# A change to a kernel

A Trainium2 kernel in raw Bass. Each change is traced through the code before it is run; then its result is given, and at the end why.

## The inputs

From the reference program:

~~~python
D_MODEL = 2048
BATCH = 1
SEQ = 256
DEPTH = 2
DEC_BATCH = 8
DEC_SEQ = 1
PAST_LEN = 2048
PAGE_SIZE = 128
N_EVEN = (DEPTH + 1) // 2
N_ODD = DEPTH // 2
HEAD_DIM = 128
H_A = D_MODEL // (2 * HEAD_DIM)
DK_A = HEAD_DIM
DV_A = HEAD_DIM
H_B = D_MODEL // (2 * HEAD_DIM)
DH_B = HEAD_DIM
MOBA_BLOCK = 256
MOBA_TOPK = 3
MOBA_QCHUNK = 16
ROT_DIM = DH_B // 4
ROPE_THETA = 500000.0
H_C = 8
DK_C = D_MODEL // H_C
DV_C = D_MODEL // H_C
RET_THETA = 10000.0
SCAN_CHUNK = 64
D_FF = 256 * ((8 * D_MODEL // 3 + 255) // 256)
CONV_W = 3
EPS = 1e-6
A_W = H_A * DK_A
B_W = H_B * DH_B
EVEN_IN = 4 * A_W + 3 * B_W
ODD_IN = 2 * H_C * DK_C + 2 * H_C * DV_C
PAGES_PER_BLOCK = MOBA_BLOCK // PAGE_SIZE
kernel_name = 'hgrn2_moba_retention_convffn_step'
_drawn_inputs = setup_inputs
def setup_inputs(seed: int = 0) -> dict:
    key = jax.random.key(seed)
    ks = jax.random.split(key, 24)
    f32 = jnp.float32
    n_pages = PAST_LEN // PAGE_SIZE
    used = DEC_BATCH * n_pages
    n_pool = used + max(1, used // 4)
    def nrm(k, shape, s):
        return jax.random.normal(k, shape, f32) * s
    perm = jax.random.permutation(ks[0], n_pool)
    page_table = perm[:used].reshape(DEC_BATCH, n_pages).astype(jnp.int32)
    return {
        'x_prompt': nrm(ks[1], (BATCH, SEQ, D_MODEL), 1.0),
        'x_sample': nrm(ks[2], (DEC_BATCH, DEC_SEQ, D_MODEL), 1.0),
        'cache_k': nrm(ks[3], (N_EVEN, n_pool, PAGE_SIZE, H_B, DH_B), 1.0),
        'cache_v': nrm(ks[4], (N_EVEN, n_pool, PAGE_SIZE, H_B, DH_B), 1.0),
        'page_table': page_table,
        'state_hgrn': nrm(ks[5], (N_EVEN, DEC_BATCH, H_A, DK_A, DV_A), 0.5),
        'state_ret': nrm(ks[6], (N_ODD, DEC_BATCH, H_C, DK_C, DV_C), 1.0),
        'state_conv': nrm(ks[7], (DEPTH, DEC_BATCH, CONV_W - 1, D_FF), 1.0),
        'norm_mix': 1.0 + nrm(ks[8], (DEPTH, D_MODEL), 0.05),
        'norm_ffn': 1.0 + nrm(ks[9], (DEPTH, D_MODEL), 0.05),
        'norm_final': 1.0 + nrm(ks[10], (D_MODEL,), 0.05),
        'w_in_even': nrm(ks[11], (N_EVEN, D_MODEL, EVEN_IN), D_MODEL ** -0.5),
        'w_out_even': nrm(ks[12], (N_EVEN, A_W + B_W, D_MODEL), (A_W + B_W) ** -0.5),
        'gn_hgrn': 1.0 + nrm(ks[13], (N_EVEN, A_W), 0.05),
        'lb_hgrn': nrm(ks[14], (N_EVEN, A_W), 0.5),
        'w_in_odd': nrm(ks[15], (N_ODD, D_MODEL, ODD_IN), D_MODEL ** -0.5),
        'w_out_odd': nrm(ks[16], (N_ODD, H_C * DV_C, D_MODEL), (H_C * DV_C) ** -0.5),
        'gn_ret': 1.0 + nrm(ks[17], (N_ODD, H_C * DV_C), 0.05),
        'w_ffn_in': nrm(ks[18], (DEPTH, D_MODEL, 2 * D_FF), D_MODEL ** -0.5),
        'conv_w': nrm(ks[19], (DEPTH, CONV_W, D_FF), CONV_W ** -0.5),
        'conv_b': nrm(ks[20], (DEPTH, D_FF), 0.01),
        'w_ffn_out': nrm(ks[21], (DEPTH, D_FF, D_MODEL), D_FF ** -0.5),
    }
def setup_inputs(seed=0):
    import zlib
    import numpy as np
    out = dict(_drawn_inputs(seed))
    spreads = {}
    factors = {'conv_b': 7.269}
    for name, (base, spread) in spreads.items():
        noise = np.random.default_rng([zlib.crc32(name.encode()), seed]).standard_normal(out[name].shape)
        drawn = base * np.exp(spread * noise) if base else spread * noise
        out[name] = jnp.asarray(drawn.astype(out[name].dtype))
    for name, factor in factors.items():
        out[name] = (out[name] * factor).astype(out[name].dtype)
    return out
~~~

## The kernel

This version passes the check below. Parts that the changes do not touch are left out, as marked.

~~~python
from contextlib import ExitStack
import numpy as np
import concourse.bass as bass
from concourse import mybir
F32 = mybir.dt.float32
F32R = mybir.dt.float32r
I32 = mybir.dt.int32
ALU = mybir.AluOpType
ACT = mybir.ActivationFunctionType
AX_X = mybir.AxisListType.X
P = 128
SEQ, DEC = 256, 8
TOK = SEQ + DEC
# ... lines 14 to 16 left out
HEADS = 8
PAGES = 16
PAGE = 128
BLOCKS = 8
TOPK = 3
# ... lines 22 to 28 left out
BIG = 1e30
CHUNKS = (16, 16, 12)
PAD = 2
VSLOTS = 7
WHOLE = (1, 5)
# ... lines 34 to 36 left out
V_GNH = 5 * MT
# ... lines 38 to 44 stand in the diff
ZO = ZH * HEADS
ZQKV = Z_G
SLOT = ((1, Z_Q), (1, Z_Q + 1), (1, Z_K), (1, Z_K + 1), (0, Z_G), (0, Z_G + 1), (1, Z_V), (1, Z_V + 1))
class Steps:
    def __init__(self, sem, names):
        self.sem, self.names, self.K = sem, list(names), len(names)
        self.index = {n: k + 1 for k, n in enumerate(self.names)}
        assert len(self.index) == self.K
        self.next = 0
    def start(self, engine):
        engine.sem_inc(self.sem, 1)
    def one(self, name):
        assert self.names[self.next % self.K] == name, (self.names[self.next % self.K], name)
        self.next += 1
        return 1
    def at(self, name, turn=0):
        return turn * self.K + (1 + self.index[name])
    def before(self, turn):
        return turn * self.K + 1
class Phase:
    def __init__(self, kind, weights, first, tiles, ktu, src, t0):
        self.kind, self.w, self.first, self.n, self.ktu, self.src, self.t0 = kind, weights, first, tiles, ktu, src, t0
# ... lines 67 to 69 left out
def hybrid_step(nc, x_in, vecs, conv_state, w_even_in, w_even_out, w_odd_in, w_odd_out, w_f0_in, w_f0_o0, w_f0_o1,
# ... lines 71 to 74 left out
    with ctx:
        def sb(name, shape, dt=F32, stack=ctx):
            return stack.enter_context(nc.sbuf_tensor(name, shape, dt))
        def sem(name):
            return ctx.enter_context(nc.semaphore(name))
# ... lines 80 to 91 left out
        with ExitStack() as part:
# ... lines 93 to 97 left out
            blk = sb("blk", [P, 2 * P], F32, part)
            mx2 = sb("mx2", [P, 2], F32, part)
            nmx = sb("nmx", [P, 2], F32, part)
# ... lines 101 to 109 stand in the diff
        vec = sb("vec", [P, V_ALL])
        with ExitStack() as part:
            v_spare0 = sb("v_spare0", [P, HEADS * P], F32, part)
# ... lines 113 to 119 left out
        ones = sb("ones", [P, P])
        ident = sb("ident", [P, P])
        with ExitStack() as part:
            def se(name, shape, dt=F32):
                return sb(name, shape, dt, part)
            ze = se("ze", [P, ZE, TOK])
            S = se("S", [P, DEC, PAGES, HEADS])
            cau = se("cau", [P, 384])
            with ExitStack() as sub:
                v_spare1 = sb("v_spare1", [P, HEADS * P], F32, sub)
            ropeb = se("ropeb", [32, 2, TOK])
            rt = se("rt", [32, 2, TOK])
            perm = se("perm", [32, 32])
# ... lines 133 to 135 left out
            own = se("own", [P, DEC, HEADS])
            po = se("po", [P, DEC, HEADS])
            qk = se("qk", [P, HEADS, DEC])
            mxt = se("mxt", [P, DEC, HEADS])
            mxa = se("mxa", [P, DEC, HEADS])
            mx64 = se("mx64", [64, 1])
# ... lines 142 to 148 stand in the diff
                kring = sb("kring", [P, 4, HEADS * P], F32, sub)
# ... lines 150 to 219 left out
        st = [ctx.enter_context(nc.psum_tensor(f"stream{n}", [P, 512], F32)) for n in range(2)]
# ... lines 221 to 225 left out
        E_IN = add("z_even", w_even_in, 0, ZE, 4, hA)
# ... lines 227 to 249 left out
        hi_done, lo_done, unit_used, tile_free = sem("hi_done"), sem("lo_done"), sem("unit_used"), sem("tile_free")
# ... lines 251 to 262 left out
        RV = Steps(sem("rope_vector"), ["cos", "sin", "add"])
        q8_turned, q8_saved, q_picked, q_spread, q_copied = sem("q8_turned"), sem("q8_saved"), sem("q_picked"), sem("q_spread"), sem("q_copied")
        pt_landed = sem("pt_landed")
        k_landed = [sem(f"k_landed{n}") for n in range(4)]
        k_used, s_saved = sem("k_used"), sem("s_saved")
        kv_stored = sem("kv_stored")
# ... lines 269 to 271 left out
        GV = Steps(sem("hgrn_gates_vector"),
                   ["ls", "mxf", "cum", "c", "dk"] + [f"d{l}{s}" for l in range(LEVELS) for s in "lr"] + ["qe"])
        GA = Steps(sem("hgrn_gates_scalar"), ["abs", "exp", "ln", "ka", "fg", "dke", "levels"])
        gates_squashed = sem("gates_squashed")
        HV = Steps(sem("hgrn_vector"),
                   ["qdec", "vm", "qm"] + [f"{w}{c}" for c in range(2) for w in ("pra", "prb", "fold_a", "fold_b", "att")] + [ "s1", "s2", "s3", "s4"] + [f"sn{b}" for b in range(DEC)] + ["var", "n1", "n2", "rstd", "og", "gated", "o_lo"])
        HA = Steps(sem("hgrn_scalar"),
                   ["v_rows", "k_rows", "kv8", "ebl", "eb", "so8", "o_p", "o_s", "square", "lnv", "rough", "o_hi"])
# ... lines 280 to 294 stand in the diff
                   + ["att", "k0", "k1", "qm", "vm", "s0_0", "s0_1", "s0_2", "s0_3", "s1_0", "s1_1", "s1_2", "s1_3",
                      "mean", "oc", "var", "n1", "n2", "rstd", "og", "gated", "o_lo"])
        QA = Steps(sem("ret_scalar"), ["v_rows", "kv0", "kv1", "kv2", "kv3", "o_p", "sfin", "ro0", "ro1", "ro2", "ro3", "o_s", "square", "silu", "lnv", "rough", "o_hi"])
        QP = Steps(sem("ret_tensor"), ["v_turned", "att", "k_turned", "t8", "o", "sfin", "kv0_0", "kv0_1", "kv0_2", "kv0_3",
# ... lines 299 to 301 left out
        XV, NFA = Steps(sem("final_sum"), ["sum"]), sem("final_square")
        consts = [(ident[:, :], c_ident), (eye8[:, :], c_eye8), (eye[:, :, :], c_eye), (cau[:, :], c_causal),
# ... lines 304 to 310 stand in the diff
            return vec[:, bass.ds(t, 1)]
        def v_slot(n):
            n = n % VSLOTS
# ... lines 314 to 317 left out
        def _(sp):
# ... lines 319 to 330 left out
                    sp.wait_ge(HP.sem, HP.at("so", h))
# ... lines 332 to 343 left out
            def load_pair(p, i, at=None):
                for half in range(4):
                    n = p.ktu * P
                    row = (i * 2 + p.first if at is None else at) + half // 2
                    if not (isinstance(i, int) and p is phases[0] and i == 0):
                        row = row if isinstance(i, int) else sp.snap(row)
                        sp.wait_ge(lo_done, i * 8 + (p.u0 + 2 * half + 2 - SLOTS))
                        if p is E_OUT and isinstance(i, int):
                            raw_released(half)
                    src = p.w[bass.ds(row, 1), half % 2, :, :].rearrange("o p (s n) -> p (o s) n", s=2)
                    sp.dma_start(raw[:, 2 * half:2 * half + 2, 0:n], src).then_inc(raw_landed[half], 16)
            for p in phases:
# ... lines 356 to 360 left out
                if p is O_IN:
                    for i in range(ZQKV // 2):
                        load_pair(p, i)
                    with sp.Fori(0, HEADS - 1) as h:
# ... lines 365 to 370 stand in the diff
            for c in range(4):
                sp.wait_ge(y_ready, 4 * c + 4)
                sp.dma_start(y_out[:, 4 * c:4 * c + 4, :], x[:, 4 * c:4 * c + 4, :]).then_inc(y_stored, 16)
            sp.wait_ge(y_stored, 64)
        @block.tensor
        def _(pe):
            mm, tr = nc.tensor.matmul, nc.tensor.transpose
            for steps in (BP, HP, SP_, QP):
                steps.start(pe)
            def stream_tile(p, i, j, last_k=None, whole=False, between={}):
                bank = st[j][:, 0:TOK]
                if not (isinstance(i, int) and p.t0 + 2 * i + j < 2):
                    pe.wait_ge(tile_free, 2 * i + (p.t0 + j - 1))
                for k in range(4):
                    pe.wait_ge(lo_done, 8 * i + (p.u0 + 4 * j + k + 1))
                    for q in range(p.ktu):
                        kt, c = k * p.ktu + q, slice(q * P, (q + 1) * P)
                        hi, lo = whi[:, 4 * j + k, c], wlo[:, 4 * j + k, c]
                        first, last = kt == 0, kt == 4 * p.ktu - 1
                        if p is E_IN and isinstance(i, int) and i == 0 and j == 0:
                            pe.wait_ge(first_lo, kt + 1)
                        if last_k is not None and last:
                            pe.wait_ge(NV.sem, NV.at("lo", MT * last_k - 1))
                        if whole:
                            ins = mm(bank, wgain[:, 4 * j + k, c], x[:, kt, :], start=first, stop=last)
                            continue
                        mm(bank, hi, p.src[0][:, kt, :], start=first, stop=False)
                        mm(bank, hi, p.src[1][:, kt, :], start=False, stop=False)
                        ins = mm(bank, lo, p.src[0][:, kt, :], start=False, stop=last)
                    ins.then_inc(unit_used, 1)
                    if k in between:
                        between[k]()
# ... lines 403 to 420 left out
            def swap_halves(t):
                pe.wait_ge(tile_free, t + 1)
                if t >= 4:
                    pe.wait_ge(RV.sem, RV.at("sin", t - 4))
                mm(m[t % 4][0:32, 0:TOK], perm[:, :], ze[0:32, t, :], start=True, stop=True).then_inc(RP, 1)
# ... lines 426 to 448 left out
            def value_pages(b, first, last):
                if first == 0:
                    pe.wait_ge(pb_ready, b + 1)
                    if b:
                        pe.wait_ge(om_ready, 4 * b)
                for g in range(first, last):
                    n = PAGES * b + g
                    pe.wait_ge(v_landed[n % VSLOTS], 16 * (n // VSLOTS + 1))
                    for j in range(4):
                        ins = mm(st[0][32 * j:32 * j + 8, 0:2 * P], Pb[:, g * HEADS:(g + 1) * HEADS], v_slot(n)[:, j * 2 * P:(j + 1) * 2 * P],
                                 start=(g == 0), stop=(g == PAGES - 1), tile_position=(0, 32 * j))
                    ins.then_inc(v_used, 1)
            def value_columns(b):
# ... lines 462 to 464 left out
                for h in range(HEADS):
                    ins = mm(m[5][:, SEQ + h:SEQ + h + 1], om[:, h * P:(h + 1) * P], ones[32:40, 0:1], start=(h == 0), stop=(h == HEADS - 1),
                             skip_group_check=True)
# ... lines 468 to 474 stand in the diff
                ins.then_inc(HP.sem, HP.one("v_turned"))
# ... lines 476 to 481 left out
                tr(m[5][0:8, P:2 * P], ze[:, Z_IA + h, SEQ:TOK], ident[:, :]).then_inc(HP.sem, HP.one("t8"))
                pe.wait_ge(GV.sem, GV.before(h + 1))
                for c, banks in enumerate(((0, 1), (3, 4))):
                    for l in range(LEVELS + 1):
                        s = slice(c * P, (c + 1) * P)
                        k_, q_ = (EL[:, l, s], QE[:, l, s]) if l < LEVELS else (ka[par][:, s], ze[:, Z_QA + h, s])
# ... lines 488 to 495 stand in the diff
                    r = slice((c % 2) * CHUNK, (c % 2 + 1) * CHUNK)
                    ins = mm(m[4 - c % 2][:, (c // 2) * P:(c // 2 + 1) * P], hk[r, c // 2, :], hv[r, c // 2, :], start=(c < 2),
# ... lines 498 to 511 left out
                value_pages(h, 10, 12)
                pe.wait_ge(HV.sem, HV.at(f"sn{DEC - 1}", h))
                for b in range(DEC):
                    ins = mm(m[3][0:8, 0:P], qm[:, b, :], S0[:, b, :], start=(b == 0), stop=(b == DEC - 1))
                ins.then_inc(HP.sem, HP.one("so"))
                attention_weights(h)
                pe.wait_ge(HA.sem, HA.at("so8", h))
                mm(m[4][:, 0:8], so8[:, :], ident[0:8, 0:8], start=True, stop=True).then_inc(HP.sem, HP.one("so_turned"))
                value_pages(h, 12, 16)
                pe.wait_ge(HA.sem, HA.at("square", h))
                mm(m[0][:, 0:TOK], ones[:, :], t1[:, :], start=True, stop=True).then_inc(HP.sem, HP.one("ssum"))
                attention_out(h)
                value_columns(h)
            def retention_stage(h, par, stage):
# ... lines 526 to 573 left out
                    sample_out(1).then_inc(QP.sem, QP.one("so"))
                elif stage == 5:
                    pe.wait_ge(QA.sem, QA.at("ro3", h))
                    for e in range(2):
                        ins = mm(m[0][:, e * 8:(e + 1) * 8], ro4[:, e * P:(e + 1) * P], eye4[:, :], start=(e == 0), stop=(e == 1),
                                 skip_group_check=True)
# ... lines 580 to 621 left out
            stream_tile(E_IN, 1, 0, between={1: lambda: swap_halves(0)})
            for t in range(3, HEADS):
# ... lines 624 to 656 stand in the diff
# ... lines 657 to 659 left out
            pe.wait_ge(TV.sem, TV.before(1))
# ... lines 661 to 703 left out
        def _(act):
# ... lines 705 to 786 left out
            def hgrn_gates(h, piece):
                par = h % 2
                if piece == 0:
                    act.wait_ge(GV.sem, GV.before(h))
                    A(g1[:, :], ze[:, Z_FA + h, :], ACT.Abs).then_inc(GA.sem, GA.one("abs"))
                    act.wait_ge(GA.sem, GA.at("abs", h))
                    A(g2[:, :], g1[:, :], ACT.Exp, scale=-1.0).then_inc(GA.sem, GA.one("exp"))
                    act.wait_ge(GA.sem, GA.at("exp", h))
                    A(g1[:, :], g2[:, :], ACT.Ln, bias=1.0).then_inc(GA.sem, GA.one("ln"))
                elif piece == 1:
                    act.wait_ge(GV.sem, GV.at("mxf", h))
                    A(ka[par][:, :], g2[:, :], ACT.Exp, scale=-1.0).then_inc(GA.sem, GA.one("ka"))
                    A(fg[par][:, :], lsg[:, SEQ:TOK], ACT.Exp).then_inc(GA.sem, GA.one("fg"))
                else:
                    act.wait_ge(GV.sem, GV.at("dk", h))
                    A(kd[par][:, :], kd[par][:, :], ACT.Exp).then_inc(GA.sem, GA.one("dke"))
                    act.wait_ge(GV.sem, GV.at(f"d{LEVELS - 1}r", h))
                    A(EL[:, :, :], EL[:, :, :], ACT.Exp).then_inc(GA.sem, GA.one("levels"))
            def take_weights(b):
                if b:
                    act.wait_ge(v_used, PAGES * b)
                A(Pb[:, :], S[:, b, :, :].rearrange("p g h -> p (g h)"), ACT.Copy).then_inc(pb_ready, 1)
            def hgrn_head(h):
                par, more = h % 2, h + 1 < HEADS
                act.wait_ge(HP.sem, HP.at("k_turned", h))
                A(hv[:, :, :], m[2][:, 0:SEQ].rearrange("p (s e) -> p s e", s=2), ACT.Copy).then_inc(HA.sem, HA.one("v_rows"))
                A(hk[:, :, :], m[2][:, SEQ:2 * SEQ].rearrange("p (s e) -> p s e", s=2), ACT.Copy).then_inc(HA.sem, HA.one("k_rows"))
                act.wait_ge(HP.sem, HP.at("t8", h))
                A(kv8[:, :], m[5][0:8, 0:2 * P], ACT.Copy).then_inc(HA.sem, HA.one("kv8"))
# ... lines 816 to 823 left out
                act.wait_ge(HP.sem, HP.at("so", h))
# ... lines 825 to 874 left out
                    act.wait_ge(QP.sem, QP.at("so", h))
# ... lines 876 to 931 left out
            for b in range(DEC - 1):
# ... lines 933 to 938 stand in the diff
                            hi_tile(E_IN, b * 3 + (5 + c), j)
                copy_query(b + 1)
# ... lines 941 to 968 stand in the diff
# ... lines 969 to 1015 left out
        def _(dve):
# ... lines 1017 to 1036 left out
                    .then_inc(NV.sem, NV.one("lo"))
                dve.wait_ge(NA.sem, t * 2 + NA.at("square", MT * (n - 1)))
                dve.wait_ge(NV.sem, t * 2 + NV.at("lo", MT * (n - 1)))
                v.tensor_tensor(acc[:, :], acc[:, :], sq[:, :], ALU.add).then_inc(NV.sem, NV.one("sum"))
# ... lines 1041 to 1068 left out
                        v.tensor_tensor(acc[:, :], acc[:, :], sq[:, :], ALU.add).then_inc(XV.sem, XV.one("sum"))
# ... lines 1070 to 1121 left out
            def rope(t):
                z_ = ze[0:32, t, :]
                dve.wait_ge(RP, t + 1)
                dve.wait_ge(RV.sem, RV.before(t))
                v.tensor_tensor(rt[:, 0, :], z_, ropeb[:, 0, :], ALU.mult).then_inc(RV.sem, RV.one("cos"))
                v.tensor_tensor(rt[:, 1, :], m[t % 4][0:32, 0:TOK], ropeb[:, 1, :], ALU.mult).then_inc(RV.sem, RV.one("sin"))
                dve.wait_ge(RV.sem, RV.at("sin", t))
                v.tensor_tensor(z_, rt[:, 0, :], rt[:, 1, :], ALU.add).then_inc(RV.sem, RV.one("add"))
            def score_page(b, g):
                dve.wait_ge(k_landed[g % 4], 64 * b + 16 * (g // 4 + 1))
                for h in range(HEADS):
                    kk = kring[:, g % 4, h * P:(h + 1) * P]
                    ins = v.tensor_tensor_reduce(kk, kk, qbc[:, b % 2, h * P:(h + 1) * P], 1.0, 0.0, ALU.mult, ALU.add,
                                                 Sb[:, g, h:h + 1])
                ins.then_inc(k_used, 1)
            def save_scores(b):
                dve.wait_ge(k_used, PAGES * (b + 1))
                v.tensor_copy(S[:, bass.ds(b, 1), :, :].rearrange("p o g h -> p (o g h)"),
                              Sb[:, :, :].rearrange("p g h -> p (g h)")).then_inc(s_saved, 1)
                dve.wait_ge(s_saved, b + 1)
            def attention_softmax(h):
                dve.wait_ge(BP.sem, BP.at("scores", h))
                v.tensor_tensor(sm[:, :], st[1][:, 0:384], cau[:, :], ALU.add).then_inc(BV.sem, BV.one("masked"))
                dve.wait_ge(BV.sem, BV.at("masked", h))
                for k, (a, b) in enumerate(((0, P), (P, 384))):
                    v.tensor_reduce(mx2[:, k:k + 1], sm[:, a:b], AX_X, ALU.max).then_inc(BV.sem, BV.one(f"max{k}"))
# ... lines 1148 to 1159 left out
            def hgrn_gates(h, piece):
# ... lines 1161 to 1190 left out
            def hgrn_head(h):
# ... lines 1192 to 1198 left out
                for c, (b0, b1) in enumerate(((m[0], m[1]), (m[3], m[4]))):
# ... lines 1200 to 1209 left out
                    v.tensor_tensor(pr[:, 0:2, :], pr[:, 0:2, :], pr[:, 2:4, :], ALU.add).then_inc(HV.sem, HV.one(f"fold_b{c}"))
# ... lines 1211 to 1216 stand in the diff
                dve.wait_ge(HP.sem, HP.at("U", h))
# ... lines 1218 to 1229 left out
                        .then_inc(HV.sem, HV.one(f"sn{b}"))
                attention_scale(h)
# ... lines 1232 to 1237 stand in the diff
                    v.tensor_tensor(om[:, j * 2 * P:(j + 1) * 2 * P], st[0][32 * j:32 * j + 8, 0:2 * P], blk[32 * j:32 * j + 8, :], ALU.mult)\
# ... lines 1239 to 1249 left out
                v.tensor_tensor(t2[:, :], t1[:, :], ze[:, Z_GA + h, :], ALU.mult).then_inc(HV.sem, HV.one("gated"))
                attention_out(h)
# ... lines 1252 to 1315 stand in the diff
                    for w, first, dst, s in (("q", z + Z_Q, qr, 1.0), ("k", z + Z_K, kr, RK ** -0.5)):
                        x1, x2 = zo[:, first, :], zo[:, first + 1, :]
                        if w == "q":
# ... lines 1319 to 1321 left out
                            dve.wait_ge(tile_free, ZH * h + (O_IN.t0 + ZQKV))
# ... lines 1323 to 1367 left out
                elif stage == 7:
# ... lines 1369 to 1375 left out
                    dve.wait_ge(QA.sem, QA.at("o_hi", h))
# ... lines 1377 to 1382 stand in the diff
                                       in1=hA[0][:, t, :].bitcast(F32), op0=ALU.mult, op1=ALU.subtract).then_inc(first_lo, 1)
# ... lines 1384 to 1396 left out
            share = (3, 3, 3, 3, 2, 2)
            for b in range(DEC - 1):
                g = 0
                dve.wait_ge(q_copied, b + 1)
                for n, k in enumerate(share):
                    if n in WHOLE:
                        pass_tile(E_IN, b * 3 + (5 + n // 2), n % 2)
# ... lines 1404 to 1409 stand in the diff
                save_scores(b)
            dve.wait_ge(q_copied, DEC)
            for n in range(4):
                lo_tile(E_IN, 26 + n // 2, n % 2)
                evac(E_IN, 25 + n // 2, n % 2)
                for g in range(4 * n, 4 * n + 4):
# ... lines 1416 to 1434 stand in the diff
            dve.wait_ge(HP.sem, HP.before(HEADS))
# ... lines 1436 to 1446 stand in the diff
            dve.wait_ge(kv_stored, 32)
# ... lines 1448 to 1468 left out
            def project(h, par, s):
                last = isinstance(h, int) and h == HEADS - 1
# ... lines 1471 to 1516 left out
        def _(pool):
            pool.dma_start(pt[:, :], page_table).then_inc(pt_landed, 16)
            pool.wait_ge(pt_landed, 16)
            def load_page(cache, ring, b, g, landed, used, first):
                page = pool.snap(pool.value_load(pt[0:1, bass.ds(b * PAGES + g, 1)], min_val=0, max_val=cache.shape[0] - 1))
                if not first:
                    pool.wait_ge(used, b * PAGES + (g - 3))
                pool.dma_start(ring[:, g % 4, :], cache[bass.ds(page, 1), :, :].rearrange("o t n -> t (o n)"))\
                    .then_inc(landed[g % 4], 16)
            for g in range(PAGES):
                load_page(cache_k, kring, 0, g, k_landed, k_used, g < 4)
# ... lines 1528 to 1546 stand in the diff
                    .then_inc(v_landed[n % VSLOTS], 16)
            pool.wait_ge(TV.sem, TV.before(1))
            pool.wait_ge(kv_stored, 32)
# ... lines 1550 to 1599 left out
    blk = np.zeros((P, 2, P), f)
    for h in range(HEADS):
        blk[32 * (h // 2) + h, h % 2] = 1
    blk = blk.reshape(P, 2 * P)
# ... lines 1604 to 1627 left out
    A, B = 4 * HEADS * P, HEADS * P
# ... lines 1629 to 1667 left out
~~~

## The check

Each version is built for the chip and then run in the instruction-level simulator with its race detector on. The run must end, and the outputs must be finite and agree with the reference within bounds. A version can fail by a data race, a semaphore race, a deadlock, NaN or inf, wrong values, a read of memory that it has not written, or a refusal by the build. The simulator fills memory that was never written with NaN and refuses most reads of bytes that still belong to an earlier tile.

## Change 1, to the kernel above

~~~diff
--- before.py
+++ after.py
@@ -38,7 +38,8 @@
 V_GNR = V_GNH + HEADS
 V_CONV = V_GNR + 2 * HEADS
 V_ALL = V_CONV + 2 * 4 * FT
-Z_QB, Z_KB, Z_VB, Z_QA, Z_FA, Z_IA, Z_GA = (HEADS * n for n in range(7))
+Z_QB, Z_KB, Z_GA, Z_IA, Z_FA, Z_QA, Z_VB = (HEADS * n for n in range(7))
+GROUPS = (0, 1, 6, 5, 4, 3, 2)
 ZE = 7 * HEADS
 Z_Q, Z_K, Z_V, Z_G = range(0, 8, 2)
 ZH = 8
@@ -101,9 +102,12 @@
             lsum = sb("lsum", [P, 2], F32, part)
             rl = sb("rl", [P, 2], F32, part)
         with ExitStack() as part:
-            G = sb("G", [P, DEC, BLOCKS, HEADS], F32, part)
-            cmp = sb("cmp", [P, DEC, BLOCKS, HEADS], F32, part)
-            rank = sb("rank", [P, DEC, BLOCKS, HEADS], F32, part)
+            G = sb("G", [64, BLOCKS], F32, part)
+            over = sb("over", [64, BLOCKS, BLOCKS], F32, part)
+            tie = sb("tie", [64, BLOCKS, BLOCKS], F32, part)
+            rank = sb("rank", [64, BLOCKS], F32, part)
+            drop = sb("drop", [64, BLOCKS], F32, part)
+            dropd = sb("dropd", [64, BLOCKS, 64], F32, part)
         sb("ring_space", [P, 2 * SLOTS, UNIT])
         x = sb("x", [P, MT, TOK])
         hA = (sb("hA_hi", [P, MT, TOK], F32R), sb("hA_lo", [P, MT, TOK], F32R))
@@ -142,7 +146,7 @@
             dg = se("dg", [64, 64])
             oS = se("oS", [P, HEADS, DEC])
             oS2 = se("oS2", [P, HEADS, DEC])
-            vs = se("vs", [P, HEADS, DEC])
+            before_ = se("before_", [64, BLOCKS, BLOCKS])
             Pb = se("Pb", [P, PAGES * HEADS])
             Sb = se("Sb", [P, PAGES, HEADS])
             with ExitStack() as sub:
@@ -280,15 +284,15 @@
         HP = Steps(sem("hgrn_tensor"),
                    ["v_turned", "k_turned", "t8", "lev0", "lev1", "U", "kv_a", "kv_b", "o", "so", "so_turned", "ssum"])
         h_s0_landed, hp_stored, hs_stored = sem("h_s0_landed"), sem("hp_stored"), sem("hs_stored")
-        SVn = (["qk", "vs", "clear_cmp", "rank0"] + [f"{w}{i}" for i in range(BLOCKS) for w in (("gt", "ge", "add") if 0 < i < BLOCKS - 1 else (("ge", "add") if i == 0 else ("gt", "add")))]
-               + ["keep", "minus", "bias", "tmax", "rmax", "diag", "mxa", "shift", "oshift", "tsum", "den", "rden", "p", "po"])
-        SV = Steps(sem("sel_vector"), SVn)
-        SA = Steps(sem("sel_scalar"), ["own", "G", "exp", "oexp"])
-        SP_ = Steps(sem("sel_tensor"), ["own", "gates", "mxT", "mxb", "den"])
+        SV = Steps(sem("sel_vector"), ["qk", "G", "over", "tie", "first", "worse", "rank", "drop", "dropd", "bias", "tmax", "rmax", "diag", "mxa", "shift",
+                                       "oshift", "tsum", "den", "rden"])
+        earlier_set = sem("earlier_set")
+        SA = Steps(sem("sel_scalar"), ["own", "exp", "oexp"])
+        SP_ = Steps(sem("sel_tensor"), ["own", "gates", "drop", "mxT", "mxb", "den"])
         v_landed = [sem(f"v_landed{n}") for n in range(VSLOTS)]
         v_used, v_saved = sem("v_used"), sem("v_saved")
         pb_ready, om_ready, o8_ready = sem("pb_ready"), sem("om_ready"), sem("o8_ready")
-        TV = Steps(sem("tail_vector"), ["pv", "sum", "lo"])
+        TV = Steps(sem("tail_vector"), ["pv", "sum", "share", "lo"])
         TA = Steps(sem("tail_scalar"), ["hi"])
         QV = Steps(sem("ret_vector"),
                    [f"{w}{s}" for w in "qk" for s in ("a", "b", "x1", "c", "d", "x2")]
@@ -304,7 +308,7 @@
                   (ropeb[:, :, :], c_rope_b), (perm[:, :], c_perm)]
         N_CONST = len(consts)
         oc_landed = sem("odd_const_landed")
-        hc_landed = sem("hgrn_const_landed")
+        hc_landed, blk_landed = sem("hgrn_const_landed"), sem("mask_landed")
         def tile(buf, t, a=0, b=TOK):
             return buf[:, bass.ds(t, 1), a:b].rearrange("p o n -> p (o n)")
         def col(t):
@@ -365,6 +369,11 @@
                         for n, (ahead, z) in enumerate(SLOT[::2]):
                             load_pair(p, h * (ZH // 2) + (ZQKV // 2 + n), h * ZH + (ZH * ahead + z))
                     load_pair(p, ZO // 2 - 1, ZO - 2)
+                    continue
+                if p is E_IN:
+                    for n, g in enumerate(GROUPS):
+                        with sp.Fori(n * HEADS // 2 + (n == 0), (n + 1) * HEADS // 2) as i:
+                            load_pair(p, i, i * 2 + HEADS * (g - n))
                     continue
                 with sp.Fori(1 if peeled else 0, p.n // 2) as i:
                     load_pair(p, i)
@@ -468,7 +477,8 @@
                 ins.then_inc(o8_ready, 1)
             def hgrn_head(h):
                 par = h % 2
-                value_pages(h, 0, 2)
+                if h:
+                    value_pages(h, 0, 2)
                 pe.wait_ge(GA.sem, GA.before(h + 1))
                 for c in range(2):
                     ins = tr(m[2][:, c * P:(c + 1) * P], ze[:, Z_IA + h, c * P:(c + 1) * P], ident[:, :])
@@ -488,8 +498,11 @@
                         ins = mm(m[banks[l // 4]][:, (l % 4) * P:(l % 4 + 1) * P], k_, q_, start=(l % 4 == 0),
                                  stop=(l in (3, LEVELS)), skip_group_check=True)
                     ins.then_inc(HP.sem, HP.one(f"lev{c}"))
+                if h == 0:
+                    pe.wait_ge(SV.sem, SV.at("tsum"))
+                    mm(st[0][:, 2 * P:2 * P + 64], ones[:, :], mxt[:, :, :], start=True, stop=True).then_inc(SP_.sem, SP_.one("den"))
                 attention_scores(h)
-                value_pages(h, 2, 6)
+                value_pages(h, 2 if h else 0, 6)
                 pe.wait_ge(HA.sem, HA.at("k_rows", h))
                 pe.wait_ge(HV.sem, HV.at("att1", h))
                 for c in range(NCH):
@@ -624,33 +637,35 @@
                 stream_tile(E_IN, t // 2, t % 2, between={0: lambda t=t: swap_halves(t - 2)})
             stream_tile(E_IN, 4, 0, between={0: lambda: (swap_halves(HEADS - 2), swap_halves(HEADS - 1)), 2: turn_queries})
             stream_tile(E_IN, 4, 1, between={0: first_query})
-            with pe.Fori(0, 7) as b:
+            def sample_tiles(b, keys):
                 for c in range(3):
                     for j in range(2):
-                        stream_tile(E_IN, b * 3 + (5 + c), j, whole=2 * c + j in WHOLE)
+                        t = (b * 3 + (5 + c)) * 2 + j
+                        swap = {0: lambda t=t: swap_halves(t - 2)} if keys and Z_KB <= t - 2 < Z_KB + HEADS else {}
+                        stream_tile(E_IN, b * 3 + (5 + c), j, whole=2 * c + j in WHOLE, between=swap)
                     if c == 1:
                         pe.wait_ge(q_picked, b + 2)
                         pe.wait_ge(q_copied, b + 1)
                         spread_query()
+            for b in range(2):
+                sample_tiles(b, True)
+            with pe.Fori(2, 7) as b:
+                sample_tiles(b, False)
             stream(E_IN, 26, 28)
-            pe.wait_ge(q_copied, DEC)
-            for h in range(HEADS):
-                swap_halves(Z_KB + h)
-            pe.wait_ge(RV.sem, RV.before(2 * HEADS))
-            pe.wait_ge(s_saved, DEC)
             pe.wait_ge(SV.sem, SV.at("qk"))
             mm(m[0][:, 0:64], ones[:, :], qk[:, :, :], start=True, stop=True).then_inc(SP_.sem, SP_.one("own"))
-            Sv = S[:, :, :, :].rearrange("p b (j two) h -> p b j two h", two=2)
-            for k in range(2):
-                ins = mm(m[1][:, :], ones[:, :], Sv[:, :, :, k, :], start=(k == 0), stop=(k == 1))
+            pe.wait_ge(s_saved, DEC)
+            for g in range(PAGES):
+                ins = mm(m[1][0:64, g // 2:g // 2 + 1], S[:, :, g, :], ones[:, 0:1], start=(g == 0), stop=(g == PAGES - 1), skip_group_check=True)
             ins.then_inc(SP_.sem, SP_.one("gates"))
+            pe.wait_ge(q_copied, DEC)
+            pe.wait_ge(SV.sem, SV.at("dropd"))
+            mm(m[2][:, :], ones[0:64, :], dropd[:, :, :], start=True, stop=True).then_inc(SP_.sem, SP_.one("drop"))
             pe.wait_ge(SV.sem, SV.at("tmax"))
-            tr(m[2][0:64, 0:P], mxt[:, :, :].rearrange("p b h -> p (b h)"), ident[:, :]).then_inc(SP_.sem, SP_.one("mxT"))
+            tr(m[3][0:64, 0:P], mxt[:, :, :].rearrange("p b h -> p (b h)"), ident[:, :]).then_inc(SP_.sem, SP_.one("mxT"))
             pe.wait_ge(SV.sem, SV.at("diag"))
-            mm(m[3][:, 0:64], ones[0:64, :], dg[:, :], start=True, stop=True).then_inc(SP_.sem, SP_.one("mxb"))
-            pe.wait_ge(SV.sem, SV.at("tsum"))
-            mm(m[4][:, 0:64], ones[:, :], mxt[:, :, :], start=True, stop=True).then_inc(SP_.sem, SP_.one("den"))
-            pe.wait_ge(SV.sem, SV.before(1))
+            mm(m[4][:, 0:64], ones[0:64, :], dg[:, :], start=True, stop=True).then_inc(SP_.sem, SP_.one("mxb"))
+            pe.wait_ge(SV.sem, SV.at("oshift"))
             for h in range(HEADS):
                 hgrn_head(h)
             pe.wait_ge(BV.sem, BV.before(HEADS))
@@ -933,6 +948,11 @@
                 pick_query(b + 1)
                 for c in range(3):
                     for j in range(2):
+                        if (b, c, j) == (5, 1, 0):
+                            act.wait_ge(tile_free, Z_IA + HEADS)
+                            A(ze[:, Z_IA:Z_IA + HEADS, :], ze[:, Z_IA:Z_IA + HEADS, :], ACT.Silu).then_inc(gates_squashed, 1)
+                        if (b, c, j) == (5, 2, 0):
+                            A(ze[:, Z_GA:Z_GA + HEADS, :], ze[:, Z_GA:Z_GA + HEADS, :], ACT.Sigmoid).then_inc(gates_squashed, 1)
                         if 2 * c + j in WHOLE:
                             gain_tile(E_IN, b * 3 + (5 + c), j)
                         else:
@@ -941,28 +961,22 @@
             for i in (26, 27):
                 for j in range(2):
                     hi_tile(E_IN, i, j)
-            act.wait_ge(tile_free, ZE)
-            A(ze[:, Z_IA:Z_IA + HEADS, :], ze[:, Z_IA:Z_IA + HEADS, :], ACT.Silu).then_inc(gates_squashed, 1)
-            A(ze[:, Z_GA:Z_GA + HEADS, :], ze[:, Z_GA:Z_GA + HEADS, :], ACT.Sigmoid).then_inc(gates_squashed, 1)
             nc.scalar.preload_act_table_set("natural_log_exp_and_others")
-            act.wait_ge(unit_used, 4 * ZE)
             act.wait_ge(k_used, PAGES * DEC)
             act.wait_ge(gates_squashed, 2)
+            hgrn_gates(0, 0)
             act.wait_ge(SP_.sem, SP_.at("own"))
             A(own[:, :, :], m[0][:, 0:64].rearrange("p (h b) -> p b h", h=HEADS), ACT.Copy).then_inc(SA.sem, SA.one("own"))
-            act.wait_ge(SP_.sem, SP_.at("gates"))
-            A(G[:, :, :, :].rearrange("p b j h -> p (b j h)"), m[1][:, :], ACT.Copy).then_inc(SA.sem, SA.one("G"))
-            hgrn_gates(0, 0)
             hgrn_gates(0, 1)
+            hgrn_gates(0, 2)
             act.wait_ge(SV.sem, SV.at("oshift"))
             A(S[:, :, :, :], S[:, :, :, :], ACT.Exp, scale=P ** -0.5).then_inc(SA.sem, SA.one("exp"))
             A(po[:, :, :], po[:, :, :], ACT.Exp, scale=P ** -0.5).then_inc(SA.sem, SA.one("oexp"))
-            hgrn_gates(0, 2)
-            act.wait_ge(SV.sem, SV.before(1))
+            act.wait_ge(SA.sem, SA.at("oexp"))
             take_weights(0)
             for h in range(HEADS):
                 hgrn_head(h)
-            act.wait_ge(TV.sem, TV.at("sum"))
+            act.wait_ge(TV.sem, TV.at("share"))
             A(hA[0][:, HEADS:MT, SEQ:TOK], oS2[:, :, :], ACT.Copy).then_inc(TA.sem, TA.one("hi"))
             act.wait_ge(kv_stored, 32)
             act.wait_ge(om_ready, 4 * DEC)
@@ -1211,6 +1225,8 @@
                     dve.wait_ge(HV.sem, HV.at(f"fold_b{c}", h))
                     v.tensor_tensor(Aatt[:, c, :], pr[:, 0, :], pr[:, 1, :], ALU.add).then_inc(HV.sem, HV.one(f"att{c}"))
                 attention_softmax(h)
+                if h == 0:
+                    sample_shares()
                 if more:
                     hgrn_gates(h + 1, 0)
                     hgrn_gates(h + 1, 1)
@@ -1232,6 +1248,7 @@
                 if more:
                     hgrn_gates(h + 1, 2)
                 dve.wait_ge(v_used, PAGES * (h + 1))
+                dve.wait_ge(blk_landed, 16)
                 if h:
                     dve.wait_ge(o8_ready, h)
                 for j in range(4):
@@ -1252,64 +1269,56 @@
                 dve.wait_ge(HA.sem, HA.at("o_hi", h))
                 v.tensor_tensor(hA[1][:, h, :], t2[:, :], hA[0][:, h, :].bitcast(F32), ALU.subtract).then_inc(HV.sem, HV.one("o_lo"))
             def select_blocks():
-                v.memset(cmp[:, :, :, :], 0.0).then_inc(SV.sem, SV.one("clear_cmp"))
-                v.memset(rank[:, :, :, :], 0.0).then_inc(SV.sem, SV.one("rank0"))
-                dve.wait_ge(SA.sem, SA.at("G"))
-                last = "rank0"
-                for i in range(BLOCKS):
-                    dve.wait_ge(SV.sem, SV.at(last))
-                    if i > 0:
-                        v.tensor_tensor(cmp[:, :, 0:i, :], G[:, :, i:i + 1, :].to_broadcast([P, DEC, i, HEADS]), G[:, :, 0:i, :],
-                                        ALU.is_gt).then_inc(SV.sem, SV.one(f"gt{i}"))
-                        last = f"gt{i}"
-                    if i < BLOCKS - 1:
-                        n = BLOCKS - 1 - i
-                        v.tensor_tensor(cmp[:, :, i + 1:BLOCKS, :], G[:, :, i:i + 1, :].to_broadcast([P, DEC, n, HEADS]),
-                                        G[:, :, i + 1:BLOCKS, :], ALU.is_ge).then_inc(SV.sem, SV.one(f"ge{i}"))
-                        last = f"ge{i}"
-                    dve.wait_ge(SV.sem, SV.at(last))
-                    if i > 0:
-                        ins = v.tensor_tensor(rank[:, :, 0:i, :], rank[:, :, 0:i, :], cmp[:, :, 0:i, :], ALU.add)
-                    if i < BLOCKS - 1:
-                        ins = v.tensor_tensor(rank[:, :, i + 1:BLOCKS, :], rank[:, :, i + 1:BLOCKS, :], cmp[:, :, i + 1:BLOCKS, :], ALU.add)
-                    ins.then_inc(SV.sem, SV.one(f"add{i}"))
-                    last = f"add{i}"
-                dve.wait_ge(SV.sem, SV.at(last))
-                v.tensor_scalar(cmp[:, :, :, :], rank[:, :, :, :], float(TOPK), -1.0, ALU.is_lt, ALU.add).then_inc(SV.sem, SV.one("keep"))
-                dve.wait_ge(SV.sem, SV.at("keep"))
-                v.tensor_scalar(cmp[:, :, :, :], cmp[:, :, :, :], BIG, None, ALU.mult).then_inc(SV.sem, SV.one("minus"))
-                dve.wait_ge(SV.sem, SV.at("minus"))
-                Sv = S[:, :, :, :].rearrange("p b (j two) h -> p (b j) two h", two=2)
-                kb = cmp[:, :, :, :].rearrange("p b j h -> p (b j) h")[:, :, None, :].to_broadcast([P, DEC * BLOCKS, 2, HEADS])
                 dve.wait_ge(SP_.sem, SP_.at("gates"))
-                hgrn_gates(0, 0)
-                v.tensor_tensor(Sv, Sv, kb, ALU.add).then_inc(SV.sem, SV.one("bias"))
+                v.tensor_copy(G[:, :], m[1][0:64, 0:BLOCKS]).then_inc(SV.sem, SV.one("G"))
+                dve.wait_ge(SV.sem, SV.at("G"))
+                other, this = G[:, None, :].to_broadcast([64, BLOCKS, BLOCKS]), G[:, :, None].to_broadcast([64, BLOCKS, BLOCKS])
+                v.tensor_tensor(over[:, :, :], other, this, ALU.is_gt).then_inc(SV.sem, SV.one("over"))
+                v.tensor_tensor(tie[:, :, :], other, this, ALU.is_equal).then_inc(SV.sem, SV.one("tie"))
+                dve.wait_ge(earlier_set, BLOCKS)
+                dve.wait_ge(SV.sem, SV.at("tie"))
+                v.tensor_tensor(tie[:, :, :], tie[:, :, :], before_[:, :, :], ALU.mult).then_inc(SV.sem, SV.one("first"))
+                dve.wait_ge(SV.sem, SV.at("first"))
+                v.tensor_tensor(over[:, :, :], over[:, :, :], tie[:, :, :], ALU.add).then_inc(SV.sem, SV.one("worse"))
+                dve.wait_ge(SV.sem, SV.at("worse"))
+                v.tensor_reduce(rank[:, :], over[:, :, :], AX_X, ALU.add).then_inc(SV.sem, SV.one("rank"))
+                dve.wait_ge(SV.sem, SV.at("rank"))
+                v.tensor_scalar(drop[:, :], rank[:, :], float(TOPK), -BIG, ALU.is_ge, ALU.mult).then_inc(SV.sem, SV.one("drop"))
+                dve.wait_ge(SV.sem, SV.at("drop"))
+                v.tensor_tensor(dropd[:, :, :], ident[0:64, None, 0:64].to_broadcast([64, BLOCKS, 64]),
+                                drop[:, :, None].to_broadcast([64, BLOCKS, 64]), ALU.mult).then_inc(SV.sem, SV.one("dropd"))
+                dve.wait_ge(hc_landed, 32)
+                hgrn_gates(0, 1)
+                dve.wait_ge(SP_.sem, SP_.at("drop"))
+                Sv = S[:, :, :, :].rearrange("p b (j two) h -> p b j two h", two=2)
+                kb = m[2][:, :].rearrange("p (j b h) -> p b j h", j=BLOCKS, b=DEC)
+                for b in range(DEC):
+                    ins = v.tensor_tensor(Sv[:, b], Sv[:, b], kb[:, b, :, None, :].to_broadcast([P, BLOCKS, 2, HEADS]), ALU.add)
+                ins.then_inc(SV.sem, SV.one("bias"))
                 dve.wait_ge(SV.sem, SV.at("bias"))
                 v.tensor_reduce(mxt[:, :, :], S[:, :, :, :].rearrange("p b g h -> p b h g"), AX_X, ALU.max).then_inc(SV.sem, SV.one("tmax"))
-                hgrn_gates(0, 1)
+                hgrn_gates(0, 2)
                 dve.wait_ge(SP_.sem, SP_.at("mxT"))
-                v.tensor_reduce(mx64[:, :], m[2][0:64, 0:P], AX_X, ALU.max).then_inc(SV.sem, SV.one("rmax"))
+                v.tensor_reduce(mx64[:, :], m[3][0:64, 0:P], AX_X, ALU.max).then_inc(SV.sem, SV.one("rmax"))
                 dve.wait_ge(SV.sem, SV.at("rmax"))
                 v.tensor_scalar(dg[:, :], ident[0:64, 0:64], mx64[:, :], None, ALU.mult).then_inc(SV.sem, SV.one("diag"))
                 dve.wait_ge(SP_.sem, SP_.at("mxb"))
-                v.tensor_tensor(mxa[:, :, :], m[3][:, 0:64].rearrange("p (b h) -> p b h", b=DEC), own[:, :, :], ALU.max)\
+                dve.wait_ge(SA.sem, SA.at("own"))
+                v.tensor_tensor(mxa[:, :, :], m[4][:, 0:64].rearrange("p (b h) -> p b h", b=DEC), own[:, :, :], ALU.max)\
                     .then_inc(SV.sem, SV.one("mxa"))
                 dve.wait_ge(SV.sem, SV.at("mxa"))
                 v.tensor_tensor(S[:, :, :, :], S[:, :, :, :], mxa[:, :, None, :].to_broadcast([P, DEC, PAGES, HEADS]), ALU.subtract)\
                     .then_inc(SV.sem, SV.one("shift"))
                 v.tensor_tensor(po[:, :, :], own[:, :, :], mxa[:, :, :], ALU.subtract).then_inc(SV.sem, SV.one("oshift"))
-                hgrn_gates(0, 2)
+                hgrn_gates(0, 3)
                 dve.wait_ge(SA.sem, SA.at("oexp"))
                 v.tensor_reduce(mxt[:, :, :], S[:, :, :, :].rearrange("p b g h -> p b h g"), AX_X, ALU.add).then_inc(SV.sem, SV.one("tsum"))
+            def sample_shares():
                 dve.wait_ge(SP_.sem, SP_.at("den"))
-                v.tensor_tensor(mxa[:, :, :], m[4][:, 0:64].rearrange("p (b h) -> p b h", b=DEC), po[:, :, :], ALU.add)\
+                v.tensor_tensor(mxa[:, :, :], st[0][:, 2 * P:2 * P + 64].rearrange("p (b h) -> p b h", b=DEC), po[:, :, :], ALU.add)\
                     .then_inc(SV.sem, SV.one("den"))
                 dve.wait_ge(SV.sem, SV.at("den"))
                 v.reciprocal(own[:, :, :], mxa[:, :, :]).then_inc(SV.sem, SV.one("rden"))
-                dve.wait_ge(SV.sem, SV.at("rden"))
-                v.tensor_tensor(S[:, :, :, :], S[:, :, :, :], own[:, :, None, :].to_broadcast([P, DEC, PAGES, HEADS]), ALU.mult)\
-                    .then_inc(SV.sem, SV.one("p"))
-                v.tensor_tensor(po[:, :, :], po[:, :, :], own[:, :, :], ALU.mult).then_inc(SV.sem, SV.one("po"))
             def retention_stage(h, par, stage):
                 z = ZH * par
                 if stage == 0:
@@ -1377,6 +1386,10 @@
                     v.tensor_tensor(mixed[1][:, bass.ds(h * 2, 2), :], qr[:, :, :], mixed[0][:, bass.ds(h * 2, 2), :].bitcast(F32),
                                     ALU.subtract).then_inc(QV.sem, QV.one("o_lo"))
             v.memset(ones[:, :], 1.0).then_inc(consts_set, 1)
+            v.memset(before_[:, :, :], 0.0).then_inc(earlier_set, 1)
+            dve.wait_ge(earlier_set, 1)
+            for n in range(1, BLOCKS):
+                v.memset(before_[:, n, 0:n], 1.0).then_inc(earlier_set, 1)
             for t in range(MT):
                 dve.wait_ge(first_hi, t + 1)
                 v.scalar_tensor_tensor(out=hA[1][:, t, :], in0=x[:, t, :], scalar=vec[:, V_MIX0 + t:V_MIX0 + t + 1],
@@ -1404,6 +1417,9 @@
                     else:
                         lo_tile(E_IN, b * 3 + (5 + n // 2), n % 2)
                     evac(E_IN, b * 3 + (4 + n // 2), n % 2)
+                    t = 6 * b + HEADS + n
+                    if Z_KB <= t - 2 < Z_KB + HEADS:
+                        rope(t - 2)
                     for _ in range(k):
                         score_page(b, g)
                         g += 1
@@ -1416,19 +1432,14 @@
                     score_page(DEC - 1, g)
             turn_over(E_IN, None)
             save_scores(DEC - 1)
-            for h in range(HEADS):
-                rope(Z_KB + h)
             dve.wait_ge(RV.sem, RV.before(2 * HEADS))
+            dve.wait_ge(tile_free, ZE)
             v.tensor_tensor(qk[:, :, :], ze[:, Z_QB:Z_QB + HEADS, SEQ:TOK], ze[:, Z_KB:Z_KB + HEADS, SEQ:TOK], ALU.mult)\
                 .then_inc(SV.sem, SV.one("qk"))
-            v.tensor_copy(vs[:, :, :], ze[:, Z_VB:Z_VB + HEADS, SEQ:TOK]).then_inc(SV.sem, SV.one("vs"))
-            dve.wait_ge(SV.sem, SV.at("vs"))
             dve.wait_ge(unit_used, 4 * ZE)
-            dve.wait_ge(hc_landed, 48)
-            dve.wait_ge(gates_squashed, 2)
+            dve.wait_ge(lo_done, 4 * ZE)
+            hgrn_gates(0, 0)
             select_blocks()
-            dve.wait_ge(SV.sem, SV.before(1))
-            hgrn_gates(0, 3)
             for h in range(HEADS):
                 hgrn_head(h)
             dve.wait_ge(HV.sem, HV.before(HEADS))
@@ -1436,11 +1447,13 @@
             dve.wait_ge(hs_stored, 16 * HEADS)
             dve.wait_ge(hp_stored, 16 * HEADS)
             dve.wait_ge(SV.sem, SV.before(1))
-            v.tensor_tensor(oS2[:, :, :], po[:, :, :].rearrange("p b h -> p h b"), vs[:, :, :], ALU.mult)\
+            v.tensor_tensor(oS2[:, :, :], po[:, :, :].rearrange("p b h -> p h b"), ze[:, Z_VB:Z_VB + HEADS, SEQ:TOK], ALU.mult)\
                 .then_inc(TV.sem, TV.one("pv"))
             dve.wait_ge(v_saved, DEC)
             dve.wait_ge(TV.sem, TV.at("pv"))
             v.tensor_tensor(oS2[:, :, :], oS2[:, :, :], oS[:, :, :], ALU.add).then_inc(TV.sem, TV.one("sum"))
+            dve.wait_ge(TV.sem, TV.at("sum"))
+            v.tensor_tensor(oS2[:, :, :], oS2[:, :, :], own[:, :, :].rearrange("p b h -> p h b"), ALU.mult).then_inc(TV.sem, TV.one("share"))
             dve.wait_ge(TA.sem, TA.at("hi"))
             v.tensor_tensor(hA[1][:, HEADS:MT, SEQ:TOK], oS2[:, :, :], hA[0][:, HEADS:MT, SEQ:TOK].bitcast(F32), ALU.subtract)\
                 .then_inc(TV.sem, TV.one("lo"))
@@ -1528,19 +1541,20 @@
             with pool.Fori(1, DEC) as b:
                 for g in range(PAGES):
                     load_page(cache_k, kring, b, g, k_landed, k_used, False)
-            pool.wait_ge(tile_free, ZE)
-            pool.wait_ge(RV.sem, RV.before(2 * HEADS))
-            pool.dma_start(kT_out, ze[:, Z_KB:Z_KB + HEADS, :]).then_inc(kv_stored, 16)
-            pool.dma_start(vT_out, ze[:, Z_VB:Z_VB + HEADS, :]).then_inc(kv_stored, 16)
-            pool.wait_ge(unit_used, 4 * ZE)
-            pool.wait_ge(lo_done, 4 * ZE)
             pool.wait_ge(k_used, PAGES * DEC)
             pool.wait_ge(q_copied, DEC)
             pool.dma_start(reset[:, :], c_reset).then_inc(hc_landed, 16)
-            pool.dma_start(blk[:, :], c_blk).then_inc(hc_landed, 16)
             pool.dma_start(levm[:, :, :], c_level).then_inc(hc_landed, 16)
+            pool.wait_ge(tile_free, ZE)
+            pool.wait_ge(RV.sem, RV.before(2 * HEADS))
+            pool.wait_ge(unit_used, 4 * ZE)
+            pool.wait_ge(lo_done, 4 * ZE)
+            pool.dma_start(blk[:, :], c_blk).then_inc(blk_landed, 16)
             for n in range(PAGES * DEC):
                 page = pool.snap(pool.value_load(pt[0:1, n:n + 1], min_val=0, max_val=cache_v.shape[0] - 1))
+                if n == VSLOTS:
+                    pool.dma_start(kT_out, ze[:, Z_KB:Z_KB + HEADS, :]).then_inc(kv_stored, 16)
+                    pool.dma_start(vT_out, ze[:, Z_VB:Z_VB + HEADS, :]).then_inc(kv_stored, 16)
                 if n >= VSLOTS:
                     pool.wait_ge(v_used, n - VSLOTS + 1)
                 pool.dma_start(v_slot(n), cache_v[bass.ds(page, 1), :, :].rearrange("o t n -> t (o n)"))\
~~~

### Trace

1. Hunks in order.
- `Z_*` renumbered, `GROUPS` added.
- `G/cmp/rank` become `G/over/tie/rank/drop/dropd` on 64 partitions.
- `vs` becomes `before_`.
- Step lists SV, SA, SP_, TV change; new semaphores `earlier_set`, `blk_landed`.
- SP loads E_IN by group.
- PE, head 0: value pages 0 and 1 deferred; `den` goes to `st[0][:, 256:320]`.
- PE: key swaps move into the sample tiles; selection matmuls use m[0] to m[4].
- ACT: squashes move to b = 5; `G` copy and the `unit_used` wait go.
- DVE: new `select_blocks`, `sample_shares`, `before_` memsets, early key ropes, tail `share`.
- Pool: constants earlier, `blk` split off, K/V stores at n = 7.

2. Weight order. Does each new tile get its own weights? The old group order was QB, KB, VB, QA, FA, IA, GA. The new order is QB, KB, GA, IA, FA, QA, VB, so `GROUPS = (0, 1, 6, 5, 4, 3, 2)` matches. The row is `i * 2 + HEADS * (g - n) + half // 2`. For n=2, i=8 it is 16+32=48; for n=6, i=24 it is 48-32=16 and i=27 gives 22 and 23. Ranges are 1..3, 4..7, up to 24..27, so every pair loads once. The ring wait still uses `i`.

3. Key swaps. In `sample_tiles`, t runs 10..15 for b=0 and 16..21 for b=1; swaps 8..15 fall at t=10..17. DVE evacuates t = 6b+8+n and calls `rope(t - 2)` for t=10..17, the same order. At t=10 the swap wants `tile_free` 9, already required by `stream_tile`, and RV sin 4. At t=14 it wants sin 8, given after evac(10), ahead of the evac(12) that tile 14 requires. No cycle. The swaps use m[0..3]; the banks of `spread_query` are left out, so nothing is concluded about them.

4. Moved squashes. At (5,1,0) ACT is about to make tile 42 and waits `tile_free` 32. That is evac of tile 31, b=3, n=5, which needs only tiles ACT has already supplied. Silu covers 24..31 and Sigmoid 16..23, all inside 32. Closed.

5. Selection arithmetic. `gates`: stationary `S[:, :, g, :]` is 128 by 64, out `m[1][0:64, g//2]`. Only g=0 has start. By the Trainium skill's PSUM page, that clears the bank's bits on the written quadrants; the first matmul on column 1 (g=2) therefore overwrites, and g=3 adds. Sixteen matmuls give eight block sums per (b, h). `over[i, j]` is G[j] > G[i]; `tie` times `before_`, with ones for j < i, gives the old tie rule. `drop` is 0 or -1e30. `dropd` is 8*64 = 512 columns, one bank; ones times it broadcasts drop to (j, b, h), matching the rearrange of `m[2]`. Each VectorE instruction has at most one PSUM input.

6. Step order and deadlock. Emission of SV is qk, G, over, tie, first, worse, rank, drop, dropd, bias, tmax, rmax, diag, mxa, shift, oshift, tsum, den, rden, as listed. SP_ is own, gates, drop, mxT, mxb, then den in head 0. `earlier_set` reaches 1+7 = 8 = BLOCKS. ACT now does gates piece 2 before waiting `oshift`; DVE runs its pieces 0..2 before oshift and piece 3 before waiting `oexp`. DVE needs only `own` and the earlier ACT pieces until oshift. No cycle shows, whichever DVE piece holds the `d` steps.

7. Aliased space. Old `G, cmp, rank` were 3*2048 = 6144 bytes; the new set is 32+256+256+32+32+2048 = 2656. It lies within the old footprint, which already lived beside `blk` and the value slots. DVE writes it after `unit_used` and `lo_done` reach 4*ZE, and ACT no longer writes `G`, so the removed ACT wait loses that purpose. `before_` is 256 bytes, as was `vs`. `blk` keeps the ring waits, and DVE waits `blk_landed` before its use. The homes of `reset`, `levm`, `g1` are left out.

8. Normalisation. Pb is now unnormalised exp. The tail forms (po*v + oS) * own, with own = 1/den, after `SV.before(1)`. The p b h to p h b rearrange matches. `ze[Z_VB]` is read directly; the old K/V store had its wait on `kv_stored` only at the tail, so the heads likely leave those tiles alone. Values close.

9. Reuse of m banks. PE enters head 0 after `SV.at("oshift")`. By then DVE has read m[1], m[2], m[3], m[4], and waited `SA.at("own")`, so ACT has read m[0]. Each is ordered.

10. `den` in `st[0]`. PE, head 0:
`mm(st[0][:, 2 * P:2 * P + 64], ...)` increments SP_ den, then `attention_scores(h)`, then `value_pages(h, 2 if h else 0, 6)`.
The latter writes `st[0][32*j:32*j+8, 0:256]` for j=0..3. The columns are disjoint, but `st[0]` is [P, 512] F32, 2048 bytes: exactly one bank, and the pages touch all four quadrants.
The reader is DVE in `sample_shares`: `st[0][:, 2 * P:2 * P + 64]`, all 128 partitions, after `dve.wait_ge(SP_.sem, SP_.at("den"))`.

11. Does anything hold the pages until that read ends? `value_pages(0, 0, 6)` waits `pb_ready` 1. ACT gives it in `take_weights(0)` right after `oexp`, which itself precedes tsum. For b=0 there is no `om_ready` wait. Then it waits `v_landed`, from Pool DMAs free to run for n=0..6. None involves `SV.at("den")`. No printed wait on PE names SV after `tsum`.
On the other side, DVE calls `sample_shares()` after `attention_softmax(0)`, which waits BP scores; PE issues the pages right after those scores. Six pages make 24 matmuls of 256 columns while DVE masks and reduces. The DVE read does not wait for page six either. Overlap is thus both permitted and likely.

12. Could start flags or disjoint columns excuse it? Flags do not: page 0's start clears bits, not den's data, so the value survives. The Trainium skill's PSUM page says a TensorE write and a VectorE read on one bank and quadrant collide even with disjoint columns, and asks for guarding by bank and quadrant. The ordinary use of this bank is guarded: pages of b>0 wait `om_ready` 4*b. Head 0's new reader has no such guard.

13. Remaining places. The K/V stores at n=7 still follow Pool's tile and rope waits; `kv_stored` totals 32. `TA` hi waits `share`, and `lo` follows. These close.

14. Weighing. Arithmetic, step order and reuse of the m banks hold. The one fault met is the unordered pair on bank `st[0]` in head 0: PE value pages against the DVE read of den. Its data would be right if only bytes were compared, which is the main way this could pass. Taken by bank it is a conflict, and it is the forecast failure.

Verdict before the run: it fails with a data race (chance of passing: 42 in 100).

### Result

The version was refused by the build.

~~~text
AssertionError: matmul: the stationary operand (lhsT) lowers to [[1024, 128], [128, 8], [1, 8]], which must be a [K, M] pattern with exactly one free dimension (got 3 dims including the partition dim); slice or rearrange lhsT so its free dims merge (the compiler back end: "RHS AP can only have one free dimension")
  line 1670, in kernel: hybrid_step(nc, **aps)
  line 384, in hybrid_step: @block.tensor
  line 659, in _: ins = mm(m[1][0:64, g // 2:g // 2 + 1], S[:, :, g, :], ones[:, 0:1], start=(g == 0), stop=(g == PAGES - 1), skip_group_check=True)
~~~

## Why change 1 failed

Another version passed the same check. Against the failing version (the hunks that bear on the fault; 4 others are left out):

~~~diff
--- before.py
+++ after.py
@@ -127,7 +127,7 @@
             def se(name, shape, dt=F32):
                 return sb(name, shape, dt, part)
             ze = se("ze", [P, ZE, TOK])
-            S = se("S", [P, DEC, PAGES, HEADS])
+            S = se("S", [P, PAGES, DEC, HEADS])
             cau = se("cau", [P, 384])
             with ExitStack() as sub:
                 v_spare1 = sb("v_spare1", [P, HEADS * P], F32, sub)
@@ -498,9 +498,6 @@
                         ins = mm(m[banks[l // 4]][:, (l % 4) * P:(l % 4 + 1) * P], k_, q_, start=(l % 4 == 0),
                                  stop=(l in (3, LEVELS)), skip_group_check=True)
                     ins.then_inc(HP.sem, HP.one(f"lev{c}"))
-                if h == 0:
-                    pe.wait_ge(SV.sem, SV.at("tsum"))
-                    mm(st[0][:, 2 * P:2 * P + 64], ones[:, :], mxt[:, :, :], start=True, stop=True).then_inc(SP_.sem, SP_.one("den"))
                 attention_scores(h)
                 value_pages(h, 2 if h else 0, 6)
                 pe.wait_ge(HA.sem, HA.at("k_rows", h))
@@ -527,6 +524,9 @@
                 for b in range(DEC):
                     ins = mm(m[3][0:8, 0:P], qm[:, b, :], S0[:, b, :], start=(b == 0), stop=(b == DEC - 1))
                 ins.then_inc(HP.sem, HP.one("so"))
+                if h == HEADS - 1:
+                    pe.wait_ge(SV.sem, SV.at("tsum"))
+                    mm(m[1][:, 0:64], ones[:, :], mxt[:, :, :], start=True, stop=True).then_inc(SP_.sem, SP_.one("den"))
                 attention_weights(h)
                 pe.wait_ge(HA.sem, HA.at("so8", h))
                 mm(m[4][:, 0:8], so8[:, :], ident[0:8, 0:8], start=True, stop=True).then_inc(HP.sem, HP.one("so_turned"))
@@ -656,7 +656,7 @@
             mm(m[0][:, 0:64], ones[:, :], qk[:, :, :], start=True, stop=True).then_inc(SP_.sem, SP_.one("own"))
             pe.wait_ge(s_saved, DEC)
             for g in range(PAGES):
-                ins = mm(m[1][0:64, g // 2:g // 2 + 1], S[:, :, g, :], ones[:, 0:1], start=(g == 0), stop=(g == PAGES - 1), skip_group_check=True)
+                ins = mm(m[1][0:64, g // 2:g // 2 + 1], S[:, g, :, :].rearrange("p b h -> p (b h)"), ones[:, 0:1], start=(g == 0), stop=(g == PAGES - 1), skip_group_check=True)
             ins.then_inc(SP_.sem, SP_.one("gates"))
             pe.wait_ge(q_copied, DEC)
             pe.wait_ge(SV.sem, SV.at("dropd"))
@@ -1150,8 +1150,7 @@
                 ins.then_inc(k_used, 1)
             def save_scores(b):
                 dve.wait_ge(k_used, PAGES * (b + 1))
-                v.tensor_copy(S[:, bass.ds(b, 1), :, :].rearrange("p o g h -> p (o g h)"),
-                              Sb[:, :, :].rearrange("p g h -> p (g h)")).then_inc(s_saved, 1)
+                v.tensor_copy(S[:, :, b, :], Sb[:, :, :]).then_inc(s_saved, 1)
                 dve.wait_ge(s_saved, b + 1)
             def attention_softmax(h):
                 dve.wait_ge(BP.sem, BP.at("scores", h))
@@ -1307,15 +1304,15 @@
                 v.tensor_tensor(mxa[:, :, :], m[4][:, 0:64].rearrange("p (b h) -> p b h", b=DEC), own[:, :, :], ALU.max)\
                     .then_inc(SV.sem, SV.one("mxa"))
                 dve.wait_ge(SV.sem, SV.at("mxa"))
-                v.tensor_tensor(S[:, :, :, :], S[:, :, :, :], mxa[:, :, None, :].to_broadcast([P, DEC, PAGES, HEADS]), ALU.subtract)\
+                v.tensor_tensor(S[:, :, :, :], S[:, :, :, :], mxa[:, None, :, :].to_broadcast([P, PAGES, DEC, HEADS]), ALU.subtract)\
                     .then_inc(SV.sem, SV.one("shift"))
                 v.tensor_tensor(po[:, :, :], own[:, :, :], mxa[:, :, :], ALU.subtract).then_inc(SV.sem, SV.one("oshift"))
                 hgrn_gates(0, 3)
                 dve.wait_ge(SA.sem, SA.at("oexp"))
-                v.tensor_reduce(mxt[:, :, :], S[:, :, :, :].rearrange("p b g h -> p b h g"), AX_X, ALU.add).then_inc(SV.sem, SV.one("tsum"))
+                v.tensor_reduce(mxt[:, :, :], S[:, :, :, :].rearrange("p g b h -> p b h g"), AX_X, ALU.add).then_inc(SV.sem, SV.one("tsum"))
             def sample_shares():
                 dve.wait_ge(SP_.sem, SP_.at("den"))
-                v.tensor_tensor(mxa[:, :, :], st[0][:, 2 * P:2 * P + 64].rearrange("p (b h) -> p b h", b=DEC), po[:, :, :], ALU.add)\
+                v.tensor_tensor(mxa[:, :, :], m[1][:, 0:64].rearrange("p (b h) -> p b h", b=DEC), po[:, :, :], ALU.add)\
                     .then_inc(SV.sem, SV.one("den"))
                 dve.wait_ge(SV.sem, SV.at("den"))
                 v.reciprocal(own[:, :, :], mxa[:, :, :]).then_inc(SV.sem, SV.one("rden"))
~~~

The refused operand is the stationary one in
`mm(m[1][0:64, g // 2:g // 2 + 1], S[:, :, g, :], ones[:, 0:1], ...)`.

`S` is declared `[P, DEC, PAGES, HEADS]`, that is 128 partitions of 8 × 16 × 8 = 1024 elements. Fixing `g` leaves `b` with step 16 × 8 = 128 and count 8, and `h` with step 1 and count 8. Merging them needs a `b` step of 8 × 1 = 8. Since 128 is not 8, the pattern stays `[[1024, 128], [128, 8], [1, 8]]`, exactly what the message prints. The builder asserts on it while the tensor engine's block is being emitted.

The deciding rule comes from the message: `lhsT` must have one partition dimension and exactly one free dimension.

The repair declares `S` as `[P, PAGES, DEC, HEADS]` and passes `S[:, g, :, :].rearrange("p b h -> p (b h)")`. Now `b` steps by 8 and merges with `h` into `[1, 64]`. The rearrange alone could not have merged the old slice. `save_scores` and the later views follow the new layout. This cures the fault: the operand itself becomes legal, with the same 64 columns in the same order.

The build refuses this version, so no program exists and nothing reaches a chip.

The trace in hindsight. Step 5 went wrong. It wrote "`gates`: stationary `S[:, :, g, :]` is 128 by 64", counting elements and never the steps between them. The declaration of `S` gives 128 and 1 for the two free dimensions, which cannot merge. The step then checked start flags and tie order, but not whether a stationary operand may have two free dimensions. The replaced line had `S` views as moving operand, with `ones[:, :]` stationary; the change swapped those roles, and that was the place to look.

Steps 10 to 12 forecast a conflict on `st[0]` between the `den` read and head 0's value pages. It was not run, since the build stopped first. No printed wait orders the pair, though part of the surrounding code is left out. The passing version does not have it: `den` is issued in the last head into `m[1]`, and `sample_shares` reads `m[1]`.

Step 8 closed the late read of `ze[Z_VB]` on where the old store's wait stood, which is not a trace of the writers.

To carry over. When a change makes a slice of a multi-dimensional tile the stationary operand of a matmul, work out the step and count of each free dimension and check that they merge into one; an element count of the right size is not enough.
